# A change to a kernel

A Trainium2 kernel in raw Bass. Each change is traced through the code before it is run; then its result is given, and at the end why.

## The inputs

From the reference program:

~~~python
D_MODEL = 1024
BATCH = 1
SEQ = 512
DEPTH = 1
MLSTM_HEADS = 4
MLSTM_HEAD_DIM = D_MODEL // 8
MLSTM_WIDTH = MLSTM_HEADS * MLSTM_HEAD_DIM
HGRN_HEADS = 4
HGRN_HEAD_DIM = D_MODEL // 8
HGRN_WIDTH = HGRN_HEADS * HGRN_HEAD_DIM
MIX_WIDTH = MLSTM_WIDTH + HGRN_WIDTH
CONV_WIDTH = 4
MLSTM_CHUNK = 64
HGRN_CHUNK = 16
D_FF = ((8 * D_MODEL // 3 + 255) // 256) * 256
FFN_RESIDUAL_WEIGHT = 0.5
EPS = 1e-6
N_MOD = 9
M_NEG = -1e30
PROJ_SPLITS = [MLSTM_WIDTH, MLSTM_WIDTH, MLSTM_WIDTH, MLSTM_WIDTH, 2 * MLSTM_HEADS,
               HGRN_WIDTH, HGRN_WIDTH, HGRN_WIDTH, HGRN_WIDTH]
PROJ_WIDTH = sum(PROJ_SPLITS)
PROJ_IDX = list(np.cumsum(PROJ_SPLITS)[:-1])
DEPTH_2 = 2
GRID_W = 64
N_MIXERS = 2
NA_HEADS = 16
NA_HEAD_DIM = D_MODEL // NA_HEADS
NA_KH = 8
NA_KW = 16
DA_HEADS = 8
DA_HEAD_DIM = D_MODEL // (2 * DA_HEADS)
Q_BLOCK = 128
T5_BUCKETS = 32
T5_MAX_DIST = 128
D_FF_2 = 2816
CONV_WIDTH_2 = 3
PLE_DIM = 256
N_NORMS = 5
N_A_LAYERS = (DEPTH_2 + 1) // 2
def setup_inputs(seed=0):
    out = dict(first_inputs(seed))
    for name, value in second_inputs(seed + 1).items():
        if name != "x":
            out[name + "_2"] = value
    return out
def setup_inputs(seed=0):
    import zlib
    import numpy as np
    out = dict(_drawn_inputs(seed))
    spreads = {}
    factors = {'ffn1_pre_g': 4.535,
     'ffn1_post_g': 5.387,
     'mlstm_conv_b': 37.939,
     'hgrn_norm_g': 13.445,
     'ffn2_pre_g': 4.961,
     'ffn2_post_g': 6.058,
     't5_table_2': 8.0,
     'ffn_conv_b_2': 3.868,
     'mlstm_norm_g': 4.097,
     'da_subln_g_2': 7.377,
     'hgrn_lb_logits': 3.153}
    for name, (base, spread) in spreads.items():
        noise = np.random.default_rng([zlib.crc32(name.encode()), seed]).standard_normal(out[name].shape)
        drawn = base * np.exp(spread * noise) if base else spread * noise
        out[name] = __import__('jax').numpy.asarray(drawn.astype(out[name].dtype))
    for name, factor in factors.items():
        out[name] = (out[name] * factor).astype(out[name].dtype)
    return out
~~~

## The kernel

This version passes the check below. Parts that the changes do not touch are left out, as marked.

~~~python
from contextlib import ExitStack
import numpy as np
import concourse.bass as bass
from concourse import mybir
F32 = mybir.dt.float32
F32R = mybir.dt.float32r
U8 = mybir.dt.uint8
ALU = mybir.AluOpType
ACT = mybir.ActivationFunctionType
P = 128
D = 1024
S = 512
KT = D // P
F = 2816
FT = F // P
UC = 256
UNIT = KT * UC
J = F // UC
TT = S // P
NH = 4
# ... lines 21 to 41 left out
DEFER = (6, 8, 10, 11, 13, 15)
# ... lines 43 to 49 left out
        self.eng, self.sem, self.n = eng, sem, 0
# ... lines 51 to 58 left out
def build(nc, A, out):
    ctx = ExitStack()
    with ctx:
        def sb(name, shape, dt=F32, where=ctx):
            return where.enter_context(nc.sbuf_tensor(name, shape, dt))
        def sem(name):
            return ctx.enter_context(nc.semaphore(name))
# ... lines 66 to 68 left out
        with ExitStack() as c:
            yo_ffn = sb("yo_ffn", [P, KT, S], F32, c)
        with ExitStack() as c:
            ada_y = sb("ada_y", [P, 2, UNIT], F32, c)
        with ExitStack() as c:
            yo_att = sb("yo_att", [P, KT, S], F32, c)
# ... lines 75 to 82 stand in the diff
            t5rows = sb("t5rows", [8, BIAS_ROW], F32, c)
        yl = sb("yl", [P, KT, S], F32R)
        coef = sb("coef", [P, 6, KT])
        lbc = sb("lbc", [P, 4, NH])
        raw = sb("raw", [P, 2, UNIT])
        wh = sb("wh", [P, 4, KT, P], F32R)
        wl = sb("wl", [P, 4, KT, P], F32R)
# ... lines 90 to 99 left out
        lev = sb("lev", [P, 8, P], U8)
# ... lines 101 to 114 left out
        with ExitStack() as c:
            hidh = sb("hidh", [P, FT, S], F32R, c)
            hidl = sb("hidl", [P, FT, S], F32R, c)
        with ExitStack() as c:
            ada_z = sb("ada_z", [P, 11, UNIT], F32, c)
        with ExitStack() as c:
            mqk = sb("mqk", [P, 2 * NH, S], F32, c)
            mv = sb("mv", [P, TT, S], F32, c)
            mo = sb("mo", [P, NH, S], F32, c)
            hq = sb("hq", [P, NH, S], F32, c)
            hk = sb("hk", [P, NH, S], F32, c)
            hf = sb("hf", [P, NH, S], F32, c)
            hv = sb("hv", [P, TT, S], F32, c)
            hg = sb("hg", [P, NH, S], F32, c)
            att = sb("att", [P, 4, S], F32, c)
# ... lines 130 to 157 left out
        with ExitStack() as c:
            pproj = sb("pproj", [P, KT, S], F32, c)
            gh = sb("gh", [P, KT, S], F32R, c)
            gl = sb("gl", [P, KT, S], F32R, c)
        G = [ctx.enter_context(nc.psum_tensor(f"G{i}", [P, S], F32)) for i in range(4)]
        X = [ctx.enter_context(nc.psum_tensor(f"X{i}", [P, S], F32)) for i in range(4)]
        loaded = [sem("loaded0"), sem("loaded1")]
        hi = sem("hi")
        lo = sem("lo")
        done = sem("done")
        gfree = [sem(f"gfree{i}") for i in range(8)]
# ... lines 169 to 228 left out
        nd_mm = sem("nd_mm")
        mt_mm = sem("mt_mm")
# ... lines 231 to 242 left out
        o_ready = sem("o_ready")
# ... lines 244 to 269 left out
        p_in = sem("p_in")
        ph_ready = sem("ph_ready")
# ... lines 272 to 277 stand in the diff
        W = {n: A[n][0] for n in ("ffn1_w_gate", "ffn1_w_up", "ffn1_w_down", "w_in", "w_out", "ffn2_w_gate",
                                  "ffn2_w_up", "ffn2_w_down", "na_w_qkv_2", "na_w_o_2", "da_w_qkv_2", "da_w_o_2")}
        def cols(w, c0, n=UC):
            return w[:, bass.ds(c0, n)].rearrange("(k p) n -> p k n", p=P)
        PS = G + X
        units = []
        UB = {}
        BB = {}
        TB = {}
        BANK = []
        ORD = []
        def phase(name, n_units, tiles, banks=None):
            UB[name], BB[name], TB[name] = len(units), 2 * len(units), len(BANK)
            units.extend([(name, i) for i in range(n_units)])
            for i in range(tiles):
                b = banks[i % len(banks)] if banks else (BANK[-1] + 1) % 4 if BANK else 0
                ORD.append(BANK.count(b))
                BANK.append(b)
        N_FFN_U = 2 * J + 4 * len(CHUNKS)
# ... lines 297 to 310 stand in the diff
        GATE = [lambda c: cols(W["ffn1_w_gate"], c), lambda c: cols(W["ffn2_w_gate"], c),
                lambda c: cols(A["ffn_w_in_2"][0], c), lambda c: cols(A["ffn_w_in_2"][1], c)]
        UP = [lambda c: cols(W["ffn1_w_up"], c), lambda c: cols(W["ffn2_w_up"], c),
              lambda c: cols(A["ffn_w_in_2"][0], c + F), lambda c: cols(A["ffn_w_in_2"][1], c + F)]
        DOWN = [W["ffn1_w_down"], W["ffn2_w_down"], A["ffn_w_out_2"][0], A["ffn_w_out_2"][1]]
        MIX = (("hf", 0), ("hq", 0), ("hi", 0), ("q", 0), ("v", 0), ("k", 0), ("if", 0), ("hf", 1), ("hq", 1),
# ... lines 317 to 320 left out
        QKV = [(kind, g) for g in range(4) for kind in range(3)]
# ... lines 322 to 330 left out
        for z, (kind, x) in enumerate(HEADS):
# ... lines 332 to 347 left out
            return [(BB["mix"] + b, *MIX[b // 2], b % 2, mix_tile(b // 2, b % 2)) for b in ended]
# ... lines 349 to 355 left out
        def unit_dma(n):
            name, i = units[n]
            slot = raw[:, n % 2, :]
            full = slot.rearrange("p (k n) -> p k n", n=UC)
# ... lines 360 to 370 left out
            if name == "mixo":
                return full, cols(W["w_out"], i * UC)
            layer = int(name[-1])
            if name.startswith("qkv"):
# ... lines 375 to 398 stand in the diff
                return ada_y[:, i // 4, :]
# ... lines 400 to 402 left out
        def evicted(eng, g):
            eng.wait_ge(gfree[BANK[g]], ORD[g] + 1)
        def all_evicted(eng, end):
            for b in range(4):
                eng.wait_ge(gfree[b], BANK[:end].count(b))
        def bank_free(eng, g):
            if ORD[g]:
                eng.wait_ge(gfree[BANK[g]], ORD[g])
# ... lines 411 to 433 left out
        def qk_place(x):
            i, r = divmod(x, 6)
            tile, lower = (aq, oh) if r < 2 else (ak, ol)
            n = 2 * i + r % 2
            return tile[:, n, :], qkh[:, 4 * (r // 2) + 2 * (i % 2) + r % 2, :], lower[:, n, :]
        def da_v(x):
# ... lines 440 to 445 stand in the diff
            return R[:, :] if x < 2 * NH else B2[:, 0, 0:S]
        WIN = ((0, 192, 0), (64, 256, 192), (192, 256, 192), (320, 192, 448))
# ... lines 448 to 462 left out
        rows_dram = nc.dram_tensor("t5_rows", (8, BIAS_ROW), F32, kind="Internal").ap()
# ... lines 464 to 469 stand in the diff
            ada = A["ada_w"][0].rearrange("(k p) n -> p k n", p=P)
            def load_ahead(i):
                sp.dma_start(ada_place(i).rearrange("p (k n) -> p k n", n=UC), ada[:, :, i * UC:(i + 1) * UC])\
                    .then_inc(ada_in[i], 16)
            def load(n):
                if n >= 2:
                    sp.wait_ge(lo, 2 * (n - 2) + 2)
                if units[n] == ("mix", GATE_UNIT):
                    full = raw[:, n % 2, :].rearrange("p (k n) -> p k n", n=UC)
# ... lines 479 to 484 stand in the diff
            load(1)
# ... lines 486 to 492 left out
            sp.wait_ge(row_mm, 2)
            load_ahead(10)
            sp.wait_ge(msum_ready, ADA_FIRST)
            load_ahead(12)
# ... lines 497 to 507 stand in the diff
                sp.dma_start(out.rearrange("(k p) t -> p k t", p=P)[:, k, :], h[:, k, :]).then_inc(out_sem, 16)
            sp.wait_ge(out_sem, 16 * KT)
        @block.gpsimd
        def _(pool):
# ... lines 512 to 525 left out
            def na_bands():
                pool.wait_ge(rpb_skew_out, 128)
                pool.wait_ge(done, BB["qkv0"])
                for p in range(8):
                    if p >= 2:
                        pool.wait_ge(nbias_ready, p - 1)
                    for m in range(2):
                        src = bass.AP(skew_dram.tensor, skew_dram.offset + (2 * p + m) * 16 * 8 * 480 + 7 * 32,
                                      [[8 * 480, 16], [480 - 32, 8], [1, UC]])
                        pool.dma_start(nhank[:, p % 2, m, :], src).then_inc(nhank_in[p % 2], 16)
                    if p % 2:
                        na_v(p // 2)
            def da_bands():
                pool.wait_ge(rows_skew_out, 16)
                pool.wait_ge(done, BB["qkv1"])
                for x in range(8):
                    if x >= 2:
                        pool.wait_ge(da_m, 8 * (x - 1))
# ... lines 544 to 549 stand in the diff
            for i in range(16, 36):
                if i > 16:
                    pool.wait_ge(msum_ready, ADA_SEQ.index(i - 1) + 1)
                pool.dma_start(ada_c.rearrange("p (k n) -> p k n", n=UC), ada[:, :, i * UC:(i + 1) * UC])\
# ... lines 554 to 560 left out
            for e, norm in enumerate(NORMS):
                if e == 2:
                    pool.wait_ge(rpb_out, 256)
                    for i in range(8):
                        pool.dma_start(skew_dram[:, i, :], rpb_dram.rearrange("h q r c -> (h q) (r c)"))\
                            .then_inc(rpb_skew_out, 16)
# ... lines 567 to 578 stand in the diff
                    da_bands()
        @block.scalar
        def _(act):
            st = Steps(act, act_sem)
            act.dma_start(vec[:, 0:NVEC], A["vecs"]).then_inc(vec_in, 16)
            act.dma_start(small[:, 0:8], A["small"]).then_inc(vec_in, 16)
            for k in range(KT):
                act.dma_start(h[:, k, :], A["xT"][k * P:(k + 1) * P, :]).then_inc(x_in[k], 16)
            act.dma_start(cst[:, :], A["consts"]).then_inc(consts_in, 16)
            act.wait_ge(vec_in, 32)
            nc.scalar.activation(silc[:, 0:KT], vec[:, VOFF["c"]:VOFF["c"] + KT], ACT.Silu).then_inc(setup_act, 1)
            def setup_loads():
                act.wait_ge(done, BB["ffn0"] + GU)
                act.dma_start(levels[:, :, :], A["levels"].rearrange("p (a s) -> p a s", a=2)).then_inc(setup_in, 16)
                act.dma_start(onehot[:, :], A["onehot"]).then_inc(setup_in, 16)
# ... lines 594 to 600 stand in the diff
                act.wait_ge(setup_pe, 3)
                nc.scalar.activation(lamc[:, 0:2], X[0][:, 0:2], ACT.Exp).then_inc(setup_act, 1)
                for i in range(2):
                    st.step(nc.scalar.activation(t5rows[:, i * S:(i + 1) * S], X[2 + i][0:8, :], ACT.Copy, scale=-1.0))
                st.wait()
                act.dma_start(rows_dram, t5rows[:, :]).then_inc(rows_out, 16)
            def split_hi(hh):
                if hh >= NB:
                    return
                n = hh // 2
# ... lines 611 to 622 stand in the diff
                    act.wait_ge(sq_acc, n - 1)
                nc.scalar.activation(C2[:, n % 2, :], src, ACT.Square, scale=1.0 / 32.0).then_inc(sq_ready, 1)
# ... lines 625 to 632 left out
            def root(e):
# ... lines 634 to 639 left out
                    act.wait_ge(ms_ready, POST[e])
                    of = ms[:, :]
# ... lines 642 to 650 stand in the diff
                        act.wait_ge(y_ready, n - 1)
                    st.do(nc.scalar.activation(B2[:, k % 2, 0:S], A2[:, k % 2, :], ACT.Identity,
                                               scale=scale[:, k:k + 1], bias=bias[:, k:k + 1]))
                    nc.scalar.activation(yh[:, k, :], B2[:, k % 2, 0:S], ACT.Copy).then_inc(yh_ready, 1)
# ... lines 655 to 660 left out
            def out_tile(e, k, b, g, yo):
                act.wait_ge(done, b + 1)
                square(e, k, PS[BANK[g]][:, :])
                nc.scalar.activation(yo[:, k, :], PS[BANK[g]][:, :], ACT.Identity, scale=post_scale(e)[:, k:k + 1])\
                    .then_inc(gfree[BANK[g]], 1)
# ... lines 666 to 672 left out
            def turn(n):
# ... lines 674 to 677 left out
                nc.scalar.activation(x, C2[:, 0, :], ACT.Copy).then_inc(h_turned, 1)
            def ffn(f, e):
                b0, g0, conv, hb = BB[f"ffn{f}"], TB[f"ffn{f}"], f >= 2, FT * f
                for j in range(J):
                    for i in range(2):
# ... lines 683 to 685 left out
                        if not conv:
# ... lines 687 to 691 left out
                            nc.scalar.activation(to, of, ACT.Silu).then_inc(gfree[BANK[g]], 1)
                    for i in range(2):
# ... lines 694 to 705 left out
                        nc.scalar.activation(hidh[:, 2 * j + i, :], A2[:, i, :], ACT.Copy).then_inc(hidh_ready, 1)
# ... lines 707 to 713 left out
                for s in range(12):
                    for t in range(2):
# ... lines 716 to 726 stand in the diff
                            out_tile(e, 2 * q + t, b, g0 + GU + 2 * q + t, yo_ffn)
                root(e)
                split_hi(b0 + GU + 24 + 3)
            def product(name, e, yo):
                for b in range(8):
# ... lines 732 to 739 stand in the diff
                act.wait_ge(ho_ready, x + 1)
                nc.scalar.activation(C2[:, 0, :], A2[:, x % 2, :], ACT.Square).then_inc(hsq, 1)
# ... lines 742 to 749 left out
            def head_hi(x, to):
                act.wait_ge(ho2_ready, x + 1)
                nc.scalar.activation(to, A2[:, x % 2, :], ACT.Copy).then_inc(o_hi, 1)
            def mix():
                b0 = BB["mix"]
                def token_rows(dst, half, t, g):
                    to = dst[:, 2 * t:2 * t + 2, half * UC:(half + 1) * UC]
                    nc.scalar.activation(to, PS[BANK[g]][:, :].rearrange("p (a c) -> p a c", a=2), ACT.Copy)\
                        .then_inc(gfree[BANK[g]], 1)
                def log_f(t):
                    act.wait_ge(fg_ready, t + 1)
                    nc.scalar.activation(hf[:, t, :], hf[:, t, :], ACT.Ln).then_inc(ln_ready, 1)
# ... lines 762 to 767 left out
                def block(b, kind, half, t, g):
                    if kind in "qk":
                        act.wait_ge(done, b + 1)
# ... lines 771 to 778 left out
                    act.wait_ge(done, b + 1)
                    if kind in ("v", "hi"):
                        token_rows(mv if kind == "v" else hv, half, t, g)
                        if t:
                            split_hi(b + 3)
# ... lines 784 to 789 stand in the diff
                        if kind == "hg":
                            act.wait_ge(sc_mm, 2 * TT)
                        to = {"hf": hk, "hq": hq}[kind][:, c, :] if kind != "hg" else silu_hg(c)
                        nc.scalar.activation(to, bank[:, :], ACT.Copy).then_inc(gfree[BANK[g]], 1)
# ... lines 794 to 929 left out
            def qk_upper(x):
# ... lines 931 to 933 left out
                tile, upper, _ = qk_place(x)
# ... lines 935 to 986 left out
            def attend_da(e):
# ... lines 988 to 996 left out
                for t in range(34):
# ... lines 998 to 1008 left out
                    if q == 3 and x:
# ... lines 1010 to 1019 stand in the diff
                else:
                    act.wait_ge(ms_ready, POST[e])
                nc.scalar.activation(by_column(B2[:, t % 2, 0:S]), columns_of(h[:, t, :]), ACT.Copy).then_inc(h_back, 1)
            def gate(layer, e):
# ... lines 1024 to 1043 left out
            def turn_row(n):
# ... lines 1045 to 1048 left out
                nc.scalar.activation(ada_row[64:65, :], X[2][64:65, 0:UC], ACT.Copy).then_inc(row_copied, 1)
# ... lines 1050 to 1074 left out
            for layer in range(2):
# ... lines 1076 to 1081 left out
                    y_of_h(e + 2, k, H_BASE[e + 1], yh)
# ... lines 1083 to 1093 stand in the diff
        def _(dve):
            st = Steps(dve, dve_sem)
# ... lines 1096 to 1099 left out
            def setup_one():
                st.do(nc.vector.tensor_tensor(lbc[:, 0, :], lbv[:, 0:4], lbv[:, 4:8], ALU.max))
                st.step(nc.vector.tensor_tensor(lbv[:, 0:4], lbv[:, 0:4], lbc[:, 0, :], ALU.subtract))
                nc.vector.tensor_tensor(lbv[:, 4:8], lbv[:, 4:8], lbc[:, 0, :], ALU.subtract).then_inc(setup_dve, 1)
# ... lines 1104 to 1152 left out
            def split_lo(hh):
                if hh >= NB:
                    return
                dve.wait_ge(hi, hh + 1)
                src, place = half_parts(hh)
                nc.vector.tensor_tensor(place(wl), src, f32(place(wh)), ALU.subtract).then_inc(lo, 1)
# ... lines 1159 to 1185 left out
            def low_of_h(e, k, hi_part, dst):
                dve.wait_ge(yh_ready, KT * PRE[e] + k + 1)
                to, of, upper = dst[:, k, :], h[:, k, :], f32(hi_part[:, k, :])
# ... lines 1189 to 1238 left out
            def post(e, yo, hh=None, behind=None):
                root(e)
                upper, lower = (gh, gl) if e + 1 in (10, 15) else (yh, yl)
                def times_root(k):
                    st.step(nc.vector.tensor_tensor(yo[:, k, :], yo[:, k, :], R[:, :], ALU.mult))
                def add_h(k):
                    st.wait()
                    nc.vector.tensor_tensor(h[:, k, :], h[:, k, :], yo[:, k, :], ALU.add).then_inc(h_ready, 1)
                times_root(0)
                for k in range(KT):
                    add_h(k)
                    if k + 1 < KT:
                        times_root(k + 1)
                    low_of_h(e + 1, k, upper, lower)
                    if k == 0 and hh is not None:
                        split_lo(hh)
                split_lo(behind)
                join_sums(e)
            def ffn(f, e):
                b0, g0, conv, hb = BB[f"ffn{f}"], TB[f"ffn{f}"], f >= 2, FT * f
# ... lines 1259 to 1268 left out
                for j in range(J):
                    for i in range(2):
# ... lines 1271 to 1273 left out
                        if conv:
                            n = FT * (f - 2) + 2 * j + i
                            dve.wait_ge(done, b + 1)
                            nc.vector.tensor_tensor(B2[:, i, step:S + step], PS[BANK[g]][:, :], R[:, :], ALU.mult)\
                                .then_inc(gfree[BANK[g]], 1)
# ... lines 1279 to 1295 left out
                    for i in range(2):
                        b, g = b0 + 4 * j + 2 + i, g0 + 4 * j + 2 + i
                        split_lo(b + 4)
                        dve.wait_ge(done, b + 1)
                        if conv:
                            dve.wait_ge(sg_ready, FT * (f - 2) + 2 * j + i + 1)
                        else:
                            evicted(dve, g0 + 4 * j + i)
                        hid, up = A2[:, i, :], PS[BANK[g]][:, :]
                        if f == 1:
# ... lines 1306 to 1311 stand in the diff
                            weigh(seq)
# ... lines 1313 to 1323 left out
                for s in range(12):
                    for t in range(2):
                        if not (s == 11 and t == 1):
                            split_lo(b0 + GU + 2 * s + t + 4)
                        if f == 0 and s == 6 and t == 1:
# ... lines 1329 to 1338 stand in the diff
                    .then_inc(ho2_ready, 1)
            def head_lo(x, upper, lower):
                dve.wait_ge(o_hi, x + 9)
                nc.vector.tensor_tensor(lower, A2[:, x % 2, :], f32(upper), ALU.subtract).then_inc(o_ready, 1)
# ... lines 1343 to 1346 left out
            def mix():
# ... lines 1348 to 1353 left out
                def conv(b, n, g):
# ... lines 1355 to 1360 left out
                    nc.vector.scalar_tensor_tensor(mqk[:, n, 3:S], bank[:, 0:S - 3], w[:, 0:1], mqk[:, n, 3:S],
                                                   ALU.mult, ALU.add).then_inc(gfree[BANK[g]], 1)
                def block(b, kind, half, t, g):
                    if kind in "qk":
                        conv(b, 2 * half + t + (NH if kind == "k" else 0), g)
                    if kind == "mo":
                        dve.wait_ge(done, b + 1)
# ... lines 1368 to 1388 left out
                def level_sub(x, i):
                    half = 1 << (i - 1)
                    nb = S // (2 * half)
                    src = B2[:, 0 if i <= 7 else 1, 0:S].rearrange("p (b w) -> p b w", w=2 * half)
# ... lines 1393 to 1407 left out
                def level_copy(x, i):
# ... lines 1409 to 1417 left out
                    elif i <= 7:
                        def upper(ap):
# ... lines 1420 to 1440 left out
                def weight_scores(z, x, j):
# ... lines 1442 to 1444 left out
                    if j == 0:
                        dve.wait_ge(nd_mm, z)
                    nc.vector.scalar_tensor_tensor(att[:, j, P * j:S], X[2 + n % 2][:, 0:w], DH ** -0.5,
                                                   C2[:, n % 2, 0:w], ALU.mult, ALU.mult).then_inc(s_ready, 1)
                def finish(z, kind, x, f):
                    o = A2[:, z % 2, :]
                    if kind == "H":
                        if f == 0:
                            level_copy(x, LEVELS)
                        elif f == 1:
# ... lines 1455 to 1460 stand in the diff
                            dve.wait_ge(nd_mm, z + 1)
                            nc.vector.tensor_copy(o, G[2][:, :]).then_inc(ho_ready, 1)
                            dve.wait_ge(em_ready, x + 1)
                            dve.wait_ge(mt_mm, x + 1)
# ... lines 1465 to 1492 left out
                def gate_o(s):
# ... lines 1494 to 1498 left out
                    o, gate = (mo, hf[:, x, :]) if kind == "M" else (hg, silu_hg(x))
# ... lines 1500 to 1585 left out
            def qk_lower(x):
                tile, upper, lower = qk_place(x)
# ... lines 1588 to 1711 left out
                head_lo(15, oh[:, 7, :], ol[:, 7, :])
            def gate(layer, e):
# ... lines 1714 to 1719 stand in the diff
                        dve.wait_ge(h_back, t + 1)
                        old = B2[:, t % 2, 0:S]
                    nc.vector.tensor_tensor(h[:, t, :], old, A2[:, t % 2, :], ALU.add).then_inc(h_ready, 1)
                split_lo(b0 + 4)
                split_lo(b0 + 5)
                root(e)
                for t in range(KT):
                    g = g0 + t
                    dve.wait_ge(done, b0 + t + 1)
# ... lines 1729 to 1731 left out
                    nc.vector.tensor_tensor(to, of, by, ALU.mult).then_inc(gfree[BANK[g]], 1)
# ... lines 1733 to 1770 left out
            for layer in range(2):
# ... lines 1772 to 1774 left out
                    attend_da(e)
# ... lines 1776 to 1783 stand in the diff
        def _(pe):
# ... lines 1785 to 1824 left out
            def passes(bank, w_h, w_l, xh, xl, first, last, swap=False):
                for i, (w, x) in enumerate(((w_h, xh), (w_l, xh), (w_h, xl))):
                    a, b = (x, w) if swap else (w, x)
                    ins = nc.tensor.matmul(bank, a, b, start=first and i == 0, stop=last and i == 2)
                return ins
            def gemm(b, g, xh, xl, k0=0, kn=KT, k_all=KT, middle=None, at=None):
                s = b % 4
                pe.wait_ge(lo, b + 1)
# ... lines 1833 to 1839 left out
                ins.then_inc(done, 1)
            def opening(b, g, e, count, xh, xl, before=None):
                rounds = KT if count < 4 else KT - 2
                for k in range(rounds):
                    if before is not None:
                        before(k)
                    pe.wait_ge(yh_ready, KT * PRE[e] + k + 1)
                    for i in range(count):
                        if k == 0:
                            pe.wait_ge(lo, b + i + 1)
                            bank_free(pe, g + i)
                        s = (b + i) % 4
                        nc.tensor.matmul(PS[BANK[g + i]][:, :], wh[:, s, k, :], xh[:, k, :], start=k == 0, stop=False)
                        nc.tensor.matmul(PS[BANK[g + i]][:, :], wl[:, s, k, :], xh[:, k, :], start=False, stop=False)
                    pe.wait_ge(y_ready, KT * PRE[e] + k + 1)
                    for i in range(count):
# ... lines 1856 to 1862 stand in the diff
                        s = (b + i) % 4
                        for k in (KT - 2, KT - 1):
                            ins = passes(PS[BANK[g + i]][:, :], wh[:, s, k, :], wl[:, s, k, :], xh[:, k, :],
                                         xl[:, k, :], False, k == KT - 1)
                        ins.then_inc(done, 1)
# ... lines 1868 to 1870 left out
            def token_major_steps(b, g, t, xh, xl):
                n = b // 2
                s = 2 * (n % 2)
                pe.wait_ge(lo, 2 * n + 2)
# ... lines 1875 to 1883 left out
                ins.then_inc(done, 1)
# ... lines 1885 to 1908 left out
                        .then_inc(sq_acc, 1)
# ... lines 1910 to 1915 stand in the diff
                first = 3 if e in DEFER else 4
                opening(b0, g0, e, first, yh, yl, ada_pair if f == 0 else None)
                for x in range(first, GU):
                    if f == 0 and x >= 5 and (x < 21 or x >= 22 and x % 2 == 0 or x == GU - 1):
# ... lines 1920 to 1934 left out
            def product(name, e, o_count, xh, xl, first=0):
                pe.wait_ge(o_ready, o_count)
# ... lines 1937 to 1980 left out
                yield from output_steps("mixo", 0, lambda n: o_tile(*O_ORDER[n]), moh, mol,
                                        lambda: pe.wait_ge(s_ready, TT * NH))
            def mix():
                b0, g0 = BB["mix"], TB["mix"]
# ... lines 1985 to 2110 left out
            def qkv_first(layer, e):
                b0, g0 = BB[f"qkv{layer}"], TB[f"qkv{layer}"]
# ... lines 2113 to 2122 left out
            def beside(layer):
                b0, g0 = BB[f"qkv{layer}"], TB[f"qkv{layer}"]
# ... lines 2125 to 2146 left out
            def na_scores(s):
# ... lines 2148 to 2156 left out
                for i in range(2):
                    qt = 2 * u + i
                    k0, w, _ = WIN[qt]
# ... lines 2160 to 2248 left out
            def attend_da(e):
# ... lines 2250 to 2254 left out
                for t in range(34):
                    x, q = divmod(t, 4)
                    before, behind = da_steps(t)
# ... lines 2258 to 2271 left out
                for _ in side:
# ... lines 2273 to 2295 stand in the diff
                    ada_rows(5 + k // 2)
# ... lines 2297 to 2299 left out
            stat_each(0)
# ... lines 2301 to 2309 stand in the diff
                if layer == 0:
# ... lines 2311 to 2385 left out
~~~

## The check

Each version is built for the chip and then run in the instruction-level simulator with its race detector on. The run must end, and the outputs must be finite and agree with the reference within bounds. A version can fail by a data race, a semaphore race, a deadlock, NaN or inf, wrong values, a read of memory that it has not written, or a refusal by the build. The simulator fills memory that was never written with NaN and refuses most reads of bytes that still belong to an earlier tile. The race detector takes semaphore waits and drains, with what follows from them, as order. Queue order serves between TensorE's matmuls and transposes, except in the row-tile case below; on another engine it does not order a compute instruction's write after an earlier compute instruction's read, whatever the distance. It also counts as data races, when nothing orders them, two engines on one PSUM bank and 32-partition quadrant, reads included; two matmuls from different row tiles of one tiling mode into one bank and quadrant; and two Pool instructions in which different Q7 cores both read or both write the same 16 partitions, the cores being counted from each operand's start partition. A wait on an engine's compute instruction covers its earlier compute instructions. Most reads of SBUF or PSUM bytes last written under another tensor's name are refused, padding included.

## Change 1, to the kernel above

~~~diff
--- before.py
+++ after.py
@@ -75,8 +75,6 @@
         yh = sb("yh", [P, KT, S], F32R)
         with ExitStack() as c:
             p32 = sb("p32", [P, 2, S], F32, c)
-            ph = sb("ph", [P, 2, S], F32R, c)
-            pl = sb("pl", [P, 2, S], F32R, c)
         with ExitStack() as c:
             levels = sb("levels", [P, 2, S], F32, c)
             onehot = sb("onehot", [32, BIAS_ROW], F32, c)
@@ -272,6 +270,12 @@
         pl_ready = sem("pl_ready")
         pg_ready = sem("pg_ready")
         proj_mm = sem("proj_mm")
+        lev_ready = sem("lev_ready")
+        pw_in = sem("pw_in")
+        pw_hi = sem("pw_hi")
+        pw_lo = sem("pw_lo")
+        proj_out = sem("proj_out")
+        pproj_in = sem("pproj_in")
         dve_sem = sem("dve_steps")
         act_sem = sem("act_steps")
         out_sem = sem("out_sem")
@@ -297,14 +301,15 @@
         N_FFN_T = 4 * J + 8
         GU = 4 * J
         phase("ffn0", N_FFN_U, N_FFN_T)
+        phase("proj0", 0, 8, (0, 1, 2, 3))
         phase("mix", 17, 33, (0, 1, 2, 3) + 14 * (0, 1) + (0,))
         phase("mixo", 4, 8, (1, 0, 6, 7, 2, 3, 1, 0))
+        phase("proj1", 0, 8, (2, 3, 1, 0))
         phase("ffn1", N_FFN_U, N_FFN_T)
         for layer in range(2):
             phase(f"qkv{layer}", 12, 24, (0, 1, 2, 3) + 10 * (0, 1))
             phase(f"ao{layer}", 4, 8, (0, 1, 4, 5, 2, 3, 0, 1))
             phase(f"ffn{2 + layer}", N_FFN_U, N_FFN_T)
-            phase(f"proj{layer}", 1, 8, (2, 3))
             phase(f"gate{layer}", 4, 8, (0, 1, 2, 3))
         NU = len(units)
         NB = 2 * NU
@@ -375,24 +380,19 @@
                 return full, cols(W[("na", "da")[layer] + "_w_qkv_2"], QKV[i][0] * D + QKV[i][1] * UC)
             if name.startswith("ao"):
                 return full, cols(W[("na", "da")[layer] + "_w_o_2"], i * UC)
-            if name.startswith("gate"):
-                return full, cols(A["ple_w_gate_2"][layer], i * UC)
-            return slot.rearrange("p (k n) -> p k n", n=D), cols(A["ple_w_proj_2"][layer], 0, D)
+            return full, cols(A["ple_w_gate_2"][layer], i * UC)
         def half_parts(hh):
             n, t = divmod(hh, 2)
             name, i = units[n]
             s = hh % 4
             full = raw[:, n % 2, :].rearrange("p (k n) -> p k n", n=UC)
-            if name.startswith("proj"):
-                return raw[:, n % 2, t * D:(t + 1) * D], lambda w: w[:, s, :, :].rearrange("p k c -> p (k c)")
             if name == "mix" and i == GATE_UNIT and t:
                 return full[:, 0:1, 0:4], lambda w: w[:, s, 0:1, 0:4]
             kn = CHUNKS[(i - 2 * J) % 3][1] if name.startswith("ffn") and i >= 2 * J else KT
             return full[:, 0:kn, t * P:(t + 1) * P], lambda w: w[:, s, 0:kn, :]
         def half_free(hh):
             name, i = units[hh // 2]
-            both = name.startswith("proj") or (name.startswith("qkv") and QKV[i][0] == 2) or \
-                (name == "mix" and MIX[i][0] in ("v", "hi"))
+            both = (name.startswith("qkv") and QKV[i][0] == 2) or (name == "mix" and MIX[i][0] in ("v", "hi"))
             return (hh | 1) + 1 if both else hh + 1
         def ada_place(i):
             if i in (0, 4):
@@ -440,6 +440,14 @@
             return x % 4 * P
         def f32(ap):
             return ap.bitcast(F32)
+        def flat(ap):
+            return ap.rearrange("p a s -> p (a s)")
+        PHL = ((hidl[:, 4:6, :], hidl[:, 6:8, :]), (hidh[:, 8:10, :], hidh[:, 10:12, :]))
+        PW = ((flat(mqk[:, 4:8, :]), flat(hidh[:, 0:4, :]), flat(hidl[:, 0:4, :])),
+              (flat(att[:, :, :]), flat(hidl[:, 10:14, :]), flat(hidl[:, 18:22, :])))
+        HALVES = (slice(0, D), slice(D, 2 * D))
+        def pp(layer, t):
+            return (mo, hg)[t // 4][:, t % 4, :] if layer == 0 else (hf, hv)[t // 4][:, t % 4, :]
         def head_bank(x):
             return X[0] if x < 2 * NH else G[3]
         def head_root(x):
@@ -464,6 +472,7 @@
         rows_skew = nc.dram_tensor("t5_skew", (8, P, BIAS_ROW), F32, kind="Internal").ap()
         skew_dram = nc.dram_tensor("rpb_skew", (16 * 16, 8, 15 * 32), F32, kind="Internal").ap()
         rpb_dram = nc.dram_tensor("rpb_rows", (16, 16, 15, 32), F32, kind="Internal").ap()
+        proj_dram = nc.dram_tensor("proj_rows", (2, P, KT, S), F32, kind="Internal").ap()
         block = ctx.enter_context(nc.Block())
         @block.sync
         def _(sp):
@@ -479,6 +488,15 @@
                     sp.dma_start(full[:, :, 32:36], cols(W["w_in"], MIX_COL["if"] + 4, 4)).then_inc(fcols_in, 16)
                 dst, src = unit_dma(n)
                 sp.dma_start(dst, src).then_inc(loaded[n % 2], 16)
+            def load_p(layer):
+                sp.dma_start(p32[:, :, :], A["pT"][layer].rearrange("(k p) t -> p k t", p=P)).then_inc(p_in, 16)
+            def load_pw(layer):
+                sp.dma_start(PW[layer][0].rearrange("p (k n) -> p k n", n=D), cols(A["ple_w_proj_2"][layer], 0, D))\
+                    .then_inc(pw_in, 16)
+            def store_proj(layer):
+                for t in range(KT):
+                    evicted(sp, TB[f"proj{layer}"] + t)
+                    sp.dma_start(proj_dram[layer, :, t, :], pp(layer, t)).then_inc(proj_out, 16)
             for i in (0, 4):
                 load_ahead(i)
             load(0)
@@ -497,11 +515,27 @@
             sp.wait_ge(row_mm, 3)
             load_ahead(14)
             for n in range(4, NU):
+                if n == UB["ffn0"] + 2 * J + 10:
+                    sp.wait_ge(lev_ready, 1)
+                    load_p(0)
+                if n == UB["mixo"]:
+                    sp.wait_ge(done, BB["mixo"])
+                    load_p(1)
+                if n == UB["mix"] + 1:
+                    sp.wait_ge(done, BB["ffn0"] + GU + 20)
+                    load_pw(0)
+                if n == UB["ffn1"]:
+                    sp.wait_ge(nd_mm, 8)
+                    load_pw(1)
+                if n == UB["mix"] + 4:
+                    store_proj(0)
+                if n == UB["ffn1"] + 4:
+                    store_proj(1)
                 for layer in range(2):
-                    if n == UB[f"ffn{2 + layer}"] + 2 * J + 4:
-                        sp.wait_ge(done, BB[f"ffn{2 + layer}"] + GU)
-                        sp.dma_start(p32[:, :, :], A["pT"][layer].rearrange("(k p) t -> p k t", p=P))\
-                            .then_inc(p_in, 16)
+                    if n == UB[f"gate{layer}"] + 1:
+                        sp.wait_ge(done, BB[f"ffn{2 + layer}"] + GU + 20)
+                        sp.wait_ge(proj_out, 16 * KT * (layer + 1))
+                        sp.dma_start(pproj[:, :, :], proj_dram[layer]).then_inc(pproj_in, 16)
                 load(n)
             for k in range(KT):
                 sp.wait_ge(h_ready, H_END - KT + k + 1)
@@ -544,6 +578,18 @@
                     src = bass.AP(rows_skew.tensor, rows_skew.offset + x * P * BIAS_ROW + P - 1,
                                   [[BIAS_ROW - 1, P], [1, NAB]])
                     pool.dma_start(dbias[:, x % 2, :], src).then_inc(dbias_in[x % 2], 16)
+            def p_lower(layer):
+                pool.wait_ge(ph_ready, layer + 1)
+                ph, pl = PHL[layer]
+                nc.gpsimd.tensor_tensor(flat(pl), flat(p32[:, :, :]), f32(flat(ph)), ALU.subtract)\
+                    .then_inc(pl_ready, 1)
+            def pw_lower(layer):
+                if layer:
+                    pool.wait_ge(mt_mm, NH)
+                src, upper, lower = PW[layer]
+                for i, c in enumerate(HALVES):
+                    pool.wait_ge(pw_hi, 2 * layer + i + 1)
+                    nc.gpsimd.tensor_tensor(lower[:, c], src[:, c], f32(upper[:, c]), ALU.subtract).then_inc(pw_lo, 1)
             ada = A["ada_w"][0].rearrange("(k p) n -> p k n", p=P)
             pool.wait_ge(sq_acc, KT)
             pool.wait_ge(y_ready, KT)
@@ -567,12 +613,16 @@
                     pool.wait_ge(rows_out, 16)
                     pool.dma_start(rows_skew, rows_dram.rearrange("h (a s) -> h a s", a=1)
                                    .broadcast_to([8, P, BIAS_ROW])).then_inc(rows_skew_out, 16)
+                    p_lower(0)
+                    pw_lower(0)
                 if e == 3:
                     for n in range(NH * TT):
                         pool.wait_ge(wexp, n + 1)
                         w = C2[:, n % 2, 0:P]
                         nc.gpsimd.affine_select(out=w, in_=w, compare_op=ALU.is_ge, fill=0.0, base=0,
                                                 pattern=[[1, P]], channel_multiplier=-1).then_inc(wdiag, 1)
+                    p_lower(1)
+                    pw_lower(1)
                 if e == 7:
                     na_bands()
                 if e == 12:
@@ -594,7 +644,8 @@
                 act.dma_start(t5[:, 0:8], A["t5_table_2"]).then_inc(setup_in, 16)
             def setup():
                 act.wait_ge(setup_in, 48)
-                nc.scalar.activation(lev[:, :, :].rearrange("p (a l) s -> p a (l s)", a=2), levels[:, :, :], ACT.Copy)
+                nc.scalar.activation(lev[:, :, :].rearrange("p (a l) s -> p a (l s)", a=2), levels[:, :, :], ACT.Copy)\
+                    .then_inc(lev_ready, 1)
                 act.wait_ge(setup_dve, 1)
                 lbv = vec[:, VOFF["lb"]:VOFF["lb"] + 8]
                 nc.scalar.activation(lbv, lbv, ACT.Exp).then_inc(setup_act, 1)
@@ -611,12 +662,25 @@
                 act.wait_ge(loaded[n % 2], 16 * (n // 2 + 1))
                 if units[n] == ("mix", GATE_UNIT):
                     act.wait_ge(fcols_in, 16)
-                if hh >= 4 and units[hh // 2 - 2][0].startswith("proj"):
-                    act.wait_ge(proj_mm, KT * (int(units[hh // 2 - 2][0][-1]) + 1))
-                elif hh >= 4:
+                if hh >= 4:
                     act.wait_ge(done, half_free(hh - 4))
                 src, place = half_parts(hh)
                 nc.scalar.activation(place(wh), src, ACT.Copy).then_inc(hi, 1)
+            def p_upper(layer):
+                act.wait_ge(p_in, 16 * (layer + 1))
+                if layer:
+                    act.wait_ge(nd_mm, 2 * NH)
+                else:
+                    act.wait_ge(done, BB["ffn0"] + GU + 20)
+                nc.scalar.activation(flat(PHL[layer][0]), flat(p32[:, :, :]), ACT.Copy).then_inc(ph_ready, 1)
+            def pw_upper(layer, i):
+                act.wait_ge(pw_in, 16 * (layer + 1))
+                src, upper, _ = PW[layer]
+                nc.scalar.activation(upper[:, HALVES[i]], src[:, HALVES[i]], ACT.Copy).then_inc(pw_hi, 1)
+            def proj_tile(layer, t):
+                g = TB[f"proj{layer}"] + t
+                act.wait_ge(proj_mm, KT * layer + t + 1)
+                nc.scalar.activation(pp(layer, t), PS[BANK[g]][:, :], ACT.Copy).then_inc(gfree[BANK[g]], 1)
             def square(e, k, src):
                 n = SQ[e] + k
                 if n >= 2:
@@ -642,9 +706,13 @@
                 rsqrt(to, of, lamc[:, 5:6] if e in LATE else lamc[:, 4:5]).then_inc(rstd_ready, 1)
             def pre_bias(e, first=None):
                 if e:
+                    for t in range(2):
+                        proj_tile(e // 2 - 1, t)
                     root(e)
                 scale, bias = pre_scale(e)
                 for k in range(KT) if first is None else first:
+                    if e and 1 <= k < 7:
+                        proj_tile(e // 2 - 1, k + 1)
                     n = KT * PRE[e] + k
                     act.wait_ge(t_ready, KT * (e // 2) + k + 1)
                     if k >= 2:
@@ -716,11 +784,14 @@
                         b = b0 + GU + 2 * s + t
                         q, ch = divmod(s, 3)
                         last = s == 11 and t == 1
+                        if f == 0 and s == 10:
+                            if t == 0:
+                                p_upper(0)
+                            else:
+                                pw_upper(0, 0)
+                                pw_upper(0, 1)
                         if not last:
                             split_hi(b + 4)
-                        if conv and s == 6 and t == 0:
-                            act.wait_ge(p_in, 16 * (f - 1))
-                            nc.scalar.activation(ph[:, :, :], p32[:, :, :], ACT.Copy).then_inc(ph_ready, 1)
                         if f == 0 and s == 6 and t == 0:
                             setup()
                         if ch == 2:
@@ -732,8 +803,14 @@
                     if b < 4:
                         split_hi(BB[name] + b + 4)
                     out_tile(e, b, BB[name] + b, TB[name] + b, yo)
+                    if name == "mixo" and b == 3:
+                        p_upper(1)
                     if 4 <= b < 7:
                         split_hi(BB[name] + b + 4)
+                    if name == "mixo" and b in (4, 5):
+                        if b == 4:
+                            act.wait_ge(o_ready, 2 * NH)
+                        pw_upper(1, b - 4)
                 root(e)
                 split_hi(BB[name] + 7 + 4)
             def head_square(x):
@@ -784,6 +861,7 @@
                             split_hi(b + 4)
                         return
                     if kind == "if":
+                        act.wait_ge(proj_out, 16 * KT)
                         nc.scalar.activation(mo[0:4, 0, :], bank[0:4, :], ACT.Copy)
                         nc.scalar.activation(mo[0:4, 1, :], bank[32:36, :], ACT.Copy).then_inc(gfree[BANK[g]], 1)
                     else:
@@ -1010,10 +1088,6 @@
                         head_rsqrt(8 + x - 1)
                 head_norm(15)
                 head_hi(15, oh[:, 7, :])
-            def proj_tile(layer, t):
-                g = TB[f"proj{layer}"] + t
-                act.wait_ge(proj_mm, KT * layer + t + 1)
-                nc.scalar.activation(pproj[:, t, :], PS[BANK[g]][:, :], ACT.Copy).then_inc(gfree[BANK[g]], 1)
             def turn_back(e, t):
                 if t > 1:
                     act.wait_ge(h_ready, H_BASE[e] + t - 1)
@@ -1083,11 +1157,6 @@
                 ffn(2 + layer, e + 3)
                 for k in range(KT):
                     y_of_h(e + 4, k, H_BASE[e + 3], gh)
-                    if k < 4:
-                        proj_tile(layer, 2 * k)
-                        proj_tile(layer, 2 * k + 1)
-                    if k >= KT - 2:
-                        split_hi(BB[f"proj{layer}"] + k - 2)
                 gate(layer, e + 4)
                 e += 5
         @block.vector
@@ -1306,6 +1375,8 @@
                             hid, up = columns_of(hid), by_column(up)
                         nc.vector.tensor_tensor(hid, hid, up, ALU.mult).then_inc(gfree[BANK[g]], 1)
                         dve.wait_ge(hidh_ready, hb + 2 * j + i + 1)
+                        if f == 1 and 2 * j + i == 2:
+                            dve.wait_ge(proj_out, 2 * 16 * KT)
                         nc.vector.tensor_tensor(hidl[:, 2 * j + i, :], A2[:, i, :], f32(hidh[:, 2 * j + i, :]),
                                                 ALU.subtract).then_inc(hid_ready, 1)
                         if f == 0 and j < 10 and (i == 0 or j < 4):
@@ -1329,10 +1400,6 @@
                             setup_two()
                         if s % 3 == 2:
                             sum_tile(e + 1, 2 * (s // 3) + t, TB[f"ffn{f}"] + GU + 2 * (s // 3) + t, yo_ffn)
-                        if conv and s == 6 and t == 0:
-                            dve.wait_ge(ph_ready, f - 1)
-                            nc.vector.tensor_tensor(pl[:, :, :], p32[:, :, :], f32(ph[:, :, :]), ALU.subtract)\
-                                .then_inc(pl_ready, 1)
             def head_gain(x, gain, to):
                 dve.wait_ge(hr_ready, x + 1)
                 nc.vector.scalar_tensor_tensor(to, A2[:, x % 2, :], gain, head_root(x), ALU.mult, ALU.mult)\
@@ -1455,6 +1522,8 @@
                             dve.wait_ge(nd_mm, z + 1)
                             nc.vector.tensor_copy(o, G[2][:, :]).then_inc(ho_ready, 1)
                         elif f == 3:
+                            if z == 0:
+                                dve.wait_ge(proj_out, 16 * KT)
                             head_gain(z, vec[:, VOFF["hnorm"] + x:VOFF["hnorm"] + x + 1], hg[:, x, :])
                     else:
                         if f == 0:
@@ -1714,6 +1783,8 @@
                 b0, g0 = BB[f"gate{layer}"], TB[f"gate{layer}"]
                 def add_gate(t):
                     dve.wait_ge(pg_ready, KT * layer + t + 1)
+                    if t == 0:
+                        dve.wait_ge(pproj_in, 16 * (layer + 1))
                     st.do(nc.vector.tensor_tensor(A2[:, t % 2, :], A2[:, t % 2, :], pproj[:, t, :], ALU.mult))
                     old = h[:, t, :]
                     if layer == 0:
@@ -1776,8 +1847,7 @@
                 product(f"ao{layer}", e + 1, yo_att)
                 post(e + 1, yo_att, behind=BB[f"ffn{2 + layer}"] + 3)
                 ffn(2 + layer, e + 2)
-                post(e + 3, yo_ffn, BB[f"proj{layer}"] + 3, BB[f"proj{layer}"] + 4)
-                split_lo(BB[f"proj{layer}"] + 5)
+                post(e + 3, yo_ffn, behind=BB[f"gate{layer}"] + 3)
                 gate(layer, e + 4)
                 e += 5
         @block.tensor
@@ -1856,7 +1926,7 @@
                         ins = nc.tensor.matmul(PS[BANK[g + i]][:, :], wh[:, (b + i) % 4, k, :], xl[:, k, :],
                                                start=False, stop=k == KT - 1)
                         if k == KT - 1:
-                            ins.then_inc(done, 3 if before is not None and e in DEFER and i == 0 else 1)
+                            ins.then_inc(done, 1)
                 if count == 4:
                     pe.wait_ge(y_ready, KT * PRE[e] + KT)
                     for i in range(count):
@@ -1910,6 +1980,17 @@
             def stat_late(e):
                 pe.wait_ge(sq_acc, SQ[e] + KT)
                 nc.tensor.matmul(X[0][:, :], ones[:, :], acc[:, :], start=True, stop=True).then_inc(stat_mm, 1)
+            def proj(layer):
+                g0, (_, upper, lower), (ph, pl) = TB[f"proj{layer}"], PW[layer], PHL[layer]
+                pe.wait_ge(pl_ready, layer + 1)
+                pe.wait_ge(pw_lo, 2 * (layer + 1))
+                for t in range(KT):
+                    bank_free(pe, g0 + t)
+                    for k in range(2):
+                        c = slice(k * D + t * P, k * D + (t + 1) * P)
+                        ins = passes(PS[BANK[g0 + t]][:, :], upper[:, c], lower[:, c], ph[:, k, :], pl[:, k, :],
+                                     k == 0, k == 1)
+                    ins.then_inc(proj_mm, 1)
             def ffn(f, e):
                 b0, g0 = BB[f"ffn{f}"], TB[f"ffn{f}"]
                 seq = ADA_FIRST
@@ -2273,23 +2354,8 @@
                     pass
             def gate(layer, e):
                 b0, g0 = BB[f"gate{layer}"], TB[f"gate{layer}"]
-                bp, gp = BB[f"proj{layer}"], TB[f"proj{layer}"]
-                s = bp % 4
-                def proj(t):
-                    bank_free(pe, gp + t)
-                    for k in range(2):
-                        ins = passes(PS[BANK[gp + t]][:, :], wh[:, s + k, t, :], wl[:, s + k, t, :], ph[:, k, :],
-                                     pl[:, k, :], k == 0, k == 1)
-                    ins.then_inc(proj_mm, 1)
-                def two_tiles(k):
-                    if k == 0:
-                        pe.wait_ge(lo, bp + 2)
-                        pe.wait_ge(pl_ready, layer + 1)
-                    if k < 4:
-                        proj(2 * k)
-                        proj(2 * k + 1)
-                opening(b0, g0, e, 2, gh, gl, two_tiles)
-                for x in range(2, KT):
+                opening(b0, g0, e, 3, gh, gl)
+                for x in range(3, KT):
                     gemm(b0 + x, g0 + x, gh, gl)
             def ada_pair(k):
                 if k in (1, 2, 4):
@@ -2301,9 +2367,11 @@
             modulate(0)
             modulate(1)
             ffn(0, 0)
+            proj(0)
             pe.wait_ge(consts_in, 16)
             mix()
             product("mixo", 3, 8, moh, mol, 4)
+            proj(1)
             ffn(1, 4)
             e = 6
             for layer in range(2):
~~~

### Trace

1. Hunks in order.
 - SBUF: `ph`, `pl` go; `p32` stays.
 - Six semaphores arrive.
 - Phases: `proj{layer}` loses its unit and becomes `proj0` (before `mix`) and `proj1` (after `mixo`).
 - `unit_dma`, `half_parts`, `half_free` drop the proj case.
 - `PHL`, `PW`, `pp` place data in `hidh`, `hidl`, `mqk`, `att`, `mo`, `hg`, `hf`, `hv`.
 - DRAM `proj_rows` is added.
 - SP: `load_p`, `load_pw`, `store_proj`, reload into `pproj`, with waits inside the weight loop.
 - Pool: `p_lower`, `pw_lower`.
 - ACT: `lev_ready`, `p_upper`, `pw_upper`, early `proj_tile`, guard at `"if"`.
 - DVE: guards on `proj_out`, `pproj_in`; splits before the gate renumbered.
 - PE: `proj(layer)`, gate opening of 3, `done` increment back to 1.

2. Overlays, in 2 KiB slots from the common base: `hidh` 0-21, `hidl` 22-43; `mqk` 0-7, `mv` 8-11, `mo` 12-15, `hq` 16-19, `hk` 20-23, `hf` 24-27, `hv` 28-31, `hg` 32-35, `att` 36-39. Layer 0 uses source 4-7, upper 0-3, lower 22-25, ph 26-27, pl 28-29, outputs 12-15 and 32-35. None collide. The layer 0 operands are dead in ffn0 after `done` = GU+20 if the first chunk has 8 tiles; `CHUNKS` itself is left out.

3. Does `p32` clash with `levels` or `yl`? `p32` and `levels` both take the first 4 KiB under `yl`. `load_p(0)` waits `lev_ready`, incremented by the only printed read of `levels`. Later `yl` writes follow pool's `pl_ready`, PE's `proj_mm`, ACT's two leading `proj_tile` calls, then `yh_ready`. That chain closes the write after pool's read.

4. SP in ffn0. J = 11, so n = 32 waits for `setup()` on ACT at s = 6, block 56; ACT has then split only half 60, unit 30. For n = 35 the wait is `done` 64; half 70 is first split at block 66. Both waits are met before the withheld unit is wanted. `p_upper(0)` at block 64 waits `done` 64, and halves up to 67 are already split.

5. `proj(0)` on banks 0,1,2,3 twice. Tiles 0-3 need ffn0's last evictions. Tiles 4, 5 need tiles 0, 1, evicted before `root(2)`. Tile 6 needs tile 2, evicted at k = 1; tile 7 needs tile 3 at k = 2; tile 7 is evicted at k = 6. Could `root(2)` need a PE statistic issued after `proj(0)`? `ffn` on PE opens with no statistic for e = 4, which suggests they sit at the previous phase's end; the exact line is left out.

6. Who overwrites `mo` and `hg` before the store lands? ACT's `"if"` branch waits `proj_out` 128, all eight DMAs. DVE's row work in `mo` follows the `"if"` tile's eviction, which stands behind that wait. `head_gain` at z = 0 has its own wait. The full count means all data landed, by the Trainium skill's DMA page. `store_proj(0)` precedes unit 38, whose half 76 follows the first mix tiles, so that is in time.

7. Now n = `UB["mixo"]`. Units: ffn0 0-33, mix 34-50, mixo 51-54; BB["mixo"] = 102. SP runs `sp.wait_ge(done, BB["mixo"])` and only then `load(51)`. So unit 51 is withheld until PE has ended all blocks 0-101. Who wants unit 51 earlier?

8. `product` splits `BB[name] + b + 4` from b = 0, hence halves 102-105 must be split inside mix. The printed mix rule is four ahead: `split_hi(b + 4)`. Half 102 thus falls at block 98, or with half 103 at block 99 for a "v" or "hi" unit (`split_hi(b + 3)`, `split_hi(b + 4)` under `if t:`). `split_hi(102)` does `act.wait_ge(loaded[1], 16 * 26)`, met only by `load(51)`.

9. Can PE reach `done` 102 with ACT parked there? Mix has 34 halves and 33 tiles, the "if" unit having one tile, so relative block r > 13 is tile r - 1. Banks are (0,1,2,3), then 14 pairs (0,1), then 0. Block 101 is r = 33, tile 32, bank 0. The former user of bank 0 is tile 30, r = 31, block 99. `bank_free` for block 101 therefore waits for block 99's eviction.

10. With a column-type unit 49 (hf, hq, hg, mo, q or k), ACT evicts 98 if it owns it, then enters `split_hi(102)`. An ACT eviction of block 99 comes after that in its in-order stream. If DVE owns block 99, as for `mo`, its matching `split_lo(102)` waits `hi` 103, and if that stands before the eviction it parks as well. The cycle: SP waits `done` 102; PE block 101 waits bank 0; its evictor waits `hi` or `loaded[1]`; that waits SP.

11. Is there an escape? If unit 49 were "v" or "hi", block 99 would be evicted before the split. The tail of `MIX` and the ends of both `block` functions are left out. Printed kinds start hf, hq, hi, q, v, k, if; the output gates `mo` and `hg` are needed only near head ends, so they are the likely tail.

12. Correction to any idea that SP's old wait was alike: the old one held unit 26 of an ffn until `done` GU, while its half is split at GU+4. It had slack; this one has negative slack.

13. n = `UB["ffn1"]` = 55 waits `nd_mm` 8; half 110 is split at mixo b = 4, after the heads. n = gate+1: first half split at ffn GU+22, wait is GU+20, slack remains. The other waits are sound in count.

14. Layer 1 storage: ph/pl on slots 8-11, source `att`, upper 32-35 behind `o_ready` 2*NH, lower 40-43 behind `mt_mm`; what else lies at 40-43 is left out. `hf`/`hv` outputs are protected by `if f == 1 and 2 * j + i == 2`, since slot 24 is `hidl[2]`.

15. Gate: opening of 3 waits `lo` b0+3, and half b0+2 is split at s = 11, t = 0; half b0+3 comes from `behind`. Banks 0,1,2 are evicted by `out_tile`. `pproj` waits on `proj_out` and its use on `pproj_in`. Closed.

16. Pool operands are SBUF fp32 views and F32R outputs, all starting at partition 0; no PSUM is touched. The Trainium skill does not say anything against an F32R output there.

17. Weighing: no ordered-access fault is visible, while the wait of step 7 withholds a unit that the four-ahead split wants before the last mix tiles can be evicted. Forecast: the run should stall near the end of mix, with uncertainty only from the hidden tail of `MIX`.

Verdict before the run: it deadlocks (chance of passing: 42 in 100).

### Result

The version deadlocked.

~~~text
DeadlockException: Deadlock detected!
simulate(): machine quiescent with 22 timeline(s) still parked — deadlock:
  core 0 I-12558: parked on SemWait { wait: SyncWait { sync_type: semaphore, id: 105, ant_name: Some("gfree0"), wait_mode: sem_ge_imm, wait_value: Some(30), wait_reg: None }, receive_overhead_ns: 29 }
  core 0 I-1705: parked on SemWait { wait: SyncWait { sync_type: semaphore, id: 101, ant_name: Some("loaded1"), wait_mode: sem_ge_imm, wait_value: Some(416), wait_reg: None }, receive_overhead_ns: 4 }
  core 0 I-193: parked on SemWait { wait: SyncWait { sync_type: semaphore, id: 104, ant_name: Some("done"), wait_mode: sem_ge_imm, wait_value: Some(102), wait_reg: None }, receive_overhead_ns: 0 }
  core 0 I-5908: parked on SemWait { wait: SyncWait { sync_type: semaphore, id: 102, ant_name: Some("hi"), wait_mode: sem_ge_imm, wait_value: Some(103), wait_reg: None }, receive_overhead_ns: 7 }
  core 0 I-625: parked on SemWait { wait: SyncWait { sync_type: semaphore, id: 191, ant_name: Some("wexp"), wait_mode: sem_ge_imm, wait_value: Some(9), wait_reg: None }, receive_overhead_ns: 35 }
[cut]
~~~

## Trying a fix

Steps 7 to 10 found it: `done` 102 is SP's wait, `loaded1` 416 ACT's for unit 51, `hi` 103 DVE's, `gfree0` 30 PE's for mix tile 32. The message is cut. `load_p(1)` needs its wait, since `p32` overlays `yl`; it must withhold only a later unit: 55.

~~~diff
--- before.py
+++ after.py
@@ -519,11 +519,10 @@
                     sp.wait_ge(lev_ready, 1)
                     load_p(0)
-                if n == UB["mixo"]:
-                    sp.wait_ge(done, BB["mixo"])
-                    load_p(1)
                 if n == UB["mix"] + 1:
                     sp.wait_ge(done, BB["ffn0"] + GU + 20)
                     load_pw(0)
                 if n == UB["ffn1"]:
+                    sp.wait_ge(done, BB["mixo"])
+                    load_p(1)
                     sp.wait_ge(nd_mm, 8)
                     load_pw(1)
~~~

Units 51 to 54 now load freely, so mix can reach `done` 102. Unit 55 is first wanted at mixo `b == 4`, after `p_upper(1)`, and its load still stands behind only finished mix blocks and heads. The guard on `yl` stays. The risk is a fault that the stall hid: layer 1's storage in `hidl`, whose neighbours at slots 40 to 43 are left out, or the order of statistics around `proj(1)`. Chance of passing: 72 in 100.

The patched version passed the check.

The run confirms that the patch cures the deadlock; the patched version was not run on a chip. The wait keeps its count but gives up loading `p32` ahead of units 51 to 54. "must withhold only a later unit: 55" is too narrow: half 106 is first split in `product`, so unit 53 or 54 would serve. "`gfree0` 30 PE's" is likely, as `evicted` for tile 30 asks the same.

## Why change 1 failed

An in-order loader may wait for progress only if that progress needs no unit it still withholds. Splitting runs ahead of the matmuls, so the progress that PE must make can depend on a unit that the splitters ask for before PE itself does.

Before the change SP loaded units 51 to 54 with no wait on mix's end; `load` asked only for `lo` of two units earlier. By the code, the same semaphore cycle would hang a chip too (not run).

The trace in hindsight. The forecast was right, and steps 7 to 10 decided it; they hold.

Steps 8, 10 and 11 rested on the left-out tail of `MIX` and of mix's `block` functions. The result settles that the escape in step 11 did not occur, but not whether ACT or DVE owned the missing eviction of block 99. Step 5 on the PE statistic, step 2 on `CHUNKS` and step 14 on slots 40-43 also leaned on left-out lines; the pass of the patched version leaves no failure there.

To carry over. When a wait is put before a load in an in-order loader, compare the progress it demands with the point where the consumers first ask for that load. If they must pass that request before doing something the awaited progress needs, here freeing a bank for a matmul, the wait closes a cycle.
